# A change to a kernel

A Trainium2 kernel in raw Bass. Each change is traced through the code before it is run; then its result is given, and at the end why.

## The inputs

From the reference program:

~~~python
D_MODEL = 1024
BATCH = 1
SEQ = 1024
DEPTH = 2
DEC_BATCH = 8
DEC_SEQ = 4
PAST_LEN = 2048
PAGE_SIZE = 128
N_MIXERS = 4
GROUP_W = D_MODEL // N_MIXERS
HEAD_DIM = 64
N_HEADS = GROUP_W // HEAD_DIM
CONV_W = 3
DIL_PAIRS = ((128, 1), (512, 4), (2048, 16))
DIL_BLOCK = 128
MAX_WINDOW = 2048
DSA_TOPK = 256
DSA_QBLOCK = 128
IDX_HEADS = 4
IDX_DIM = 32
CHUNK = 128
GMLP_GROUPS = 4
ROPE_THETA = 500000.0
ROPE_FRAC = 4
D_FF = -(-8 * D_MODEL // (3 * 256)) * 256
EPS = 1e-6
SPLIT_SIZES = (GROUP_W,) * 9 + (IDX_HEADS * IDX_DIM, IDX_DIM, IDX_HEADS) + (GROUP_W,) * 2
PROJ_COLS = sum(SPLIT_SIZES)
ATTN_SCALE = HEAD_DIM ** -0.5
kernel_name = "hymba_conv_dilated_dsa_gmlp_step"
_drawn_inputs = setup_inputs
def setup_inputs(seed: int = 0) -> dict:
    key = jax.random.key(seed)
    ks = jax.random.split(key, 24)
    n_pages = PAST_LEN // PAGE_SIZE
    n_pool = (5 * DEC_BATCH * n_pages) // 4
    wb = min(MAX_WINDOW, PAST_LEN)
    def nrm(k, shape, s=1.0):
        return s * jax.random.normal(k, shape, jnp.float32)
    perm = jax.random.permutation(ks[8], n_pool)
    page_table = perm[:DEC_BATCH * n_pages].reshape(DEC_BATCH, n_pages).astype(jnp.int32)
    return {
        "x_prompt": nrm(ks[0], (BATCH, SEQ, D_MODEL)),
        "x_sample": nrm(ks[1], (DEC_BATCH, DEC_SEQ, D_MODEL)),
        "cache_conv_a": nrm(ks[2], (DEPTH, DEC_BATCH, CONV_W - 1, GROUP_W)),
        "cache_k_b": nrm(ks[3], (DEPTH, DEC_BATCH, wb, N_HEADS, HEAD_DIM)),
        "cache_v_b": nrm(ks[4], (DEPTH, DEC_BATCH, wb, N_HEADS, HEAD_DIM)),
        "cache_k_c": nrm(ks[5], (DEPTH, n_pool, PAGE_SIZE, N_HEADS, HEAD_DIM)),
        "cache_v_c": nrm(ks[6], (DEPTH, n_pool, PAGE_SIZE, N_HEADS, HEAD_DIM)),
        "cache_kidx_c": nrm(ks[7], (DEPTH, n_pool, PAGE_SIZE, IDX_DIM)),
        "page_table": page_table,
        "w_in": nrm(ks[9], (DEPTH, D_MODEL, PROJ_COLS), D_MODEL ** -0.5),
        "conv_w_a": nrm(ks[10], (DEPTH, CONV_W, GROUP_W), 0.5),
        "ln_g_d": 1.0 + nrm(ks[11], (DEPTH, GROUP_W), 0.05),
        "ln_b_d": nrm(ks[12], (DEPTH, GROUP_W), 0.02),
        "w_s_d": nrm(ks[13], (DEPTH, GMLP_GROUPS, CHUNK, CHUNK), CHUNK ** -0.5),
        "b_s_d": 1.0 + nrm(ks[14], (DEPTH, GMLP_GROUPS, CHUNK), 0.1),
        "w_o": nrm(ks[15], (DEPTH, D_MODEL, D_MODEL), D_MODEL ** -0.5),
        "w_gate": nrm(ks[16], (DEPTH, D_MODEL, D_FF), D_MODEL ** -0.5),
        "w_up": nrm(ks[17], (DEPTH, D_MODEL, D_FF), D_MODEL ** -0.5),
        "w_down": nrm(ks[18], (DEPTH, D_FF, D_MODEL), D_FF ** -0.5),
        "g_pre_mix": 1.0 + nrm(ks[19], (DEPTH, D_MODEL), 0.05),
        "g_post_mix": 1.0 + nrm(ks[20], (DEPTH, D_MODEL), 0.05),
        "g_pre_ffn": 1.0 + nrm(ks[21], (DEPTH, D_MODEL), 0.05),
        "g_post_ffn": 1.0 + nrm(ks[22], (DEPTH, D_MODEL), 0.05),
    }
def setup_inputs(seed=0):
    import zlib
    import numpy as np
    out = dict(_drawn_inputs(seed))
    spreads = {}
    factors = {'ln_b_d': 2.872}
    for name, (base, spread) in spreads.items():
        noise = np.random.default_rng([zlib.crc32(name.encode()), seed]).standard_normal(out[name].shape)
        drawn = base * np.exp(spread * noise) if base else spread * noise
        out[name] = __import__('jax').numpy.asarray(drawn.astype(out[name].dtype))
    for name, factor in factors.items():
        out[name] = (out[name] * factor).astype(out[name].dtype)
    return out
~~~

## The kernel

This version passes the check below. Parts that the changes do not touch are left out, as marked.

~~~python
from contextlib import ExitStack, contextmanager
import numpy as np
import concourse.bass as bass
from concourse import mybir
ALU = mybir.AluOpType
ACT = mybir.ActivationFunctionType
AX = mybir.AxisListType
F32 = mybir.dt.float32
BF16 = mybir.dt.bfloat16
I32 = mybir.dt.int32
F32R = mybir.dt.float32r
P = 128
D = 1024
DEPTH = 2
SEQ = 1024
DB, DT = 8, 4
PAST = 2048
PAGE = 128
PAGES = PAST // PAGE
POOL_PAGES = 5 * DB * PAGES // 4
# ... lines 21 to 32 left out
KC = D // P
FC = FF // P
NS = DB * DT
TILES = SEQ // P + 1
PT = SEQ // P
T = SEQ + NS
TH = T // 3
NBANK = 8
C_AH, C_AB, C_AC, C_BQ, C_BK, C_BV, C_CQ, C_CK, C_CV = (i * GW for i in range(9))
C_IX = 9 * GW
IXW = IXH * IXD + IXD + IXH
C_DU = C_IX + IXW
C_DV = C_DU + GW
PROJ = C_DV + GW
FAR_TILES = (PAST - 512) // 16 * DT // P
NEAR_TILES = 512 // P
BT = FAR_TILES + NEAR_TILES
CT = PAGES
BLOCKS = [[(C_IX, IXW)], [(C_CV, GW)], [(C_CQ, GW)], [(C_CK, GW)], [(C_DV, GW)], [(C_AH, P), (C_AC, P)], [(C_AH + P, P), (C_AC + P, P)],
          [(C_BQ, GW)], [(C_BK, GW)], [(C_BV, GW)], [(C_AB, GW)], [(C_DU, GW)]]
KIN = PAST // 512 * DB * P
PAGES_AT = 170720
EARLY_END = PAGES_AT + 4 * (KIN + 2 * KC * GW + P + NS + P + NS + 4 * len(SLOTS))
# ... lines 56 to 61 stand in the diff
    return slice(n * P, n * P + tok(n))
def log_count(gap):
    m = np.zeros(gap.shape, np.float32)
    for window, dil in ((128, 1), (512, 4), (2048, 16)):
        m += (gap >= 0) & (gap <= window) & (gap % dil == 0)
    return np.where(m > 0, np.log(np.maximum(m, 1)), NEG).astype(np.float32)
def constants():
    i = np.arange(P)
    out = {}
    out["ident"] = np.eye(P, dtype=np.float32)
    out["bias_b"] = log_count(SEQ - P + i[:, None] - np.arange(SEQ)[None, :]) / np.float32(SCALE)
    out["causal"] = np.where(i[None, :] <= i[:, None], 0, NEG).astype(np.float32)
    out["tril_t"] = (i[:, None] <= i[None, :]).astype(np.float32)
    r = np.arange(NS)
    b, t = r // DT, r % DT
    row = np.arange(P)
    hb, hh, ht = row // 32 + 4 * (row // 16 % 2), row // DT % NH, row % DT
    far = np.arange(FAR_TILES * P)
    far = far // DT * 16 + far % DT
# ... lines 81 to 104 left out
    pos = np.zeros((TILES, P), np.float32)
# ... lines 106 to 119 left out
def program(nc, io):
    nc.disable_value_cache = True
    with ExitStack() as es:
# ... lines 123 to 142 left out
        c.ps = es.enter_context(nc.psum_tensor("ps", [P, NBANK, 512], F32))
# ... lines 144 to 147 left out
        c.rope_h = sb("rope_h", [P, TILES, HD // 2])
        c.rope_i = sb("rope_i", [P, TILES, IXD // 2])
        c.page_rows, c.rows_next = sb("page_rows", [P, DB * PAGES // 4], I32), sb("rows_next", [P, DB * PAGES // 4], I32)
# ... lines 151 to 171 left out
def load_x(c, st):
    nc, io, ps, xT, hT = c.nc, c.io, c.ps, c.xT, c.hT
    PIECES = ((0, 3), (3, 6), (6, TILES))
    at = lambda p_: slice(PIECES[p_][0] * P, min(PIECES[p_][1] * P, T))
    wide = lambda p_: at(p_).stop - at(p_).start
    xt = nc.alloc_sbuf_tensor_at("x_tok", [P, TILES, D], F32, offset=c.m_at)
# ... lines 178 to 180 left out
    page_step, places, tables = sb("page_step", [P, 1]), sb("places", [1, DB * PAGES]), sb("tables", [1, DB * PAGES], I32)
# ... lines 182 to 184 left out
    x_in = [s(f"in{n}") for n in range(TILES)]
# ... lines 186 to 189 left out
    with nc.Block() as block:
        @block.sync
        def _(sp):
            sp.dma_start(tables[:, :], io["page_table"].rearrange("b p -> (b p)").rearrange("(o n) -> o n", o=1)).then_inc(table_in, 16)
            sp.dma_start(page_step[:, :], io["page_step"]).then_inc(table_in, 16)
            sp.dma_start(c.ident[:, :], io["ident"]).then_inc(ident_in, 16)
            for n in range(TILES):
                src = io["x_prompt"][0, n * P:n * P + P, :] if n < PT else io["x_sample"].rearrange("b t d -> (b t) d")
                sp.dma_start(xt[:tok(n), n, :], src).then_inc(x_in[n], 16)
            sp.dma_start(g, gain(io["g_pre_mix"], 0)).then_inc(g_in, 16)
            load_columns(c, sp, 0, 0)
            load_columns(c, sp, 1, 0)
            load_index_constants(c, sp)
            sp.dma_start(c.rope_h[:, :, :], io["rope_h"].rearrange("p (n w) -> p n w", n=TILES)).then_inc(rope_in, 16)
            sp.dma_start(c.rope_i[:, :, :], io["rope_i"].rearrange("p (n w) -> p n w", n=TILES)).then_inc(rope_in, 16)
            for p_, (_, end) in enumerate(PIECES):
                sp.wait_ge(kept_1, end)
                sp.wait_ge(kept_2, end)
                sp.dma_start(c.xpark.rearrange("p (k t) -> p k t", k=KC)[:, :, at(p_)], xT[:, :, at(p_)]).then_inc(c.x_parked if p_ < 2 else c.x_last_parked, 16)
            sp.wait_ge(g_in, 16)
            sp.wait_ge(rope_in, 32)
        @block.gpsimd
        def _(pool):
# ... lines 213 to 219 stand in the diff
            def turn(*tiles):
                for n in tiles:
                    m = tok(n)
                    pe.wait_ge(x_in[n], 16)
                    for half in range(2):
                        i = 2 * n + half
                        if i >= NB_TURN:
                            j = i - NB_TURN
                            pe.wait_ge(kept_2 if j % 2 else kept_1, j // 2 + 1)
                        for q in range(4):
                            k = 4 * half + q
                            ins = pe.transpose(ps[:, i % NB_TURN, q * P:q * P + m], xt[:m, n, k * P:(k + 1) * P], c.ident[:m, :m])
                        ins.then_inc(turned, 1)
            def total(p_):
                if p_:
                    pe.wait_ge(rooted, p_)
                for k in range(KC):
                    pe.wait_ge(squared, KC * p_ + k + 1)
# ... lines 238 to 240 left out
            pe.matmul(ps[:, 7, 0:DB * PAGES], c.ones[0:1, :], places[:, :], start=True, stop=True).then_inc(spread, 1)
# ... lines 242 to 248 left out
        def _(act):
# ... lines 250 to 253 left out
            def keep(*tiles):
                for n in tiles:
# ... lines 256 to 281 left out
        def _(dve):
            def keep(*tiles):
                for n in tiles:
# ... lines 285 to 298 left out
            for q in range(4):
                rows = slice(32 * q, 32 * q + 32)
                dve.tensor_scalar(c.page_rows[rows, :], ps[rows, 7, 0:DB * PAGES].rearrange("p (e q) -> p e q", q=4)[:, :, q],
                                  float(PAGE // 4), page_step[rows, 0:1], ALU.mult, ALU.add).then_inc(rows_set, 1)
            dve.wait_ge(rows_set, 4)
            dve.tensor_scalar(c.rows_next[:, :], c.page_rows[:, :], (DEPTH - 1) * POOL_PAGES * PAGE // 4, None, ALU.add)
# ... lines 305 to 309 left out
def mixer_buffers(c, st):
# ... lines 311 to 316 left out
    c.v = {"b": sb("v_b", [P, TILES, GW]), "c": sb("v_c", [P, TILES, GW])}
    c.chunk = {"b": 2, "c": 4}
    c.wi = sb("wi", [P, TILES, IXH])
    c.mask_c = sb("mask_c", [P, P * PT * (PT + 1) // 2], BF16)
    c.mask_s = sb("mask_s", [NS, PAST + NS], BF16)
    c.vn = sb("vn", [P, TILES, GW])
# ... lines 323 to 326 left out
def early_buffers(c, sem):
# ... lines 328 to 339 left out
    c.ki_sem, c.const_in = [sem(f"ki_in{ch}") for ch in range(PAST // 512)], sem("ix_const_in")
# ... lines 341 to 357 left out
def gather_index_page(c, pool, i, rows):
    page_keys = c.io["cache_kidx_c"].rearrange("l g (j c) d -> (l g j) (c d)", c=4)
    ch, b = i // DB, i % DB
    e = b * (PAST // 512) + ch
    pool.indirect_dma_start(c.ki_in[:, ch, b, :], None, page_keys,
                            bass.IndirectOffsetOnAxis(ap=rows[:, e:e + 1], axis=0)).then_inc(c.ki_sem[ch], 16)
def mask_at(n):
    return slice(P * n * (n + 1) // 2, P * (n + 1) * (n + 2) // 2)
def mix_in(c, st):
    nc, io, ps, hT, l = c.nc, c.io, c.ps, c.hT, c.l
# ... lines 368 to 375 left out
    st6, mv, ln_r = sb("ln_stats", [P, TILES, 6]), sb("ln_mv", [P, TILES, 2]), sb("ln_r", [P, TILES])
# ... lines 377 to 381 left out
    w_cols = sb("wi_col", [P, 1])
    late_v, late_e = c.vn[:, :, :].rearrange("p n t -> p (n t)"), c.ext_p[:, :, :].rearrange("p k t -> p (k t)")
    relu = late_v[:, 0:2048].rearrange("p (h t) -> p h t", h=IXH)
    ixz = late_v[:, 0:1024].rearrange("p (b t) -> p b t", b=DB)
# ... lines 386 to 389 left out
    ki_t = late_e[:, 0:1024].rearrange("p (b t) -> p b t", b=DB)
# ... lines 391 to 417 left out
    proj_done, freed_act, freed_dve = s("proj_done"), s("proj_freed_act"), s("proj_freed_dve")
    rope_1, rope_2, roped = s("rope_1"), s("rope_2"), s("roped")
    tp_done, tp_freed = s("tp_done"), s("tp_freed")
    staged_out = [s(f"staged_out{i}") for i in range(NSTAGE)]
    v_out = s("v_out")
    mv_set, mv_done, ln_rooted, ln_inv, ln_1, ln_2, ln_done, stats_done = (
        s(f"ln_{n}") for n in ("set", "mv", "rooted", "inv", "1", "2", "done", "stats_done"))
    heads_done, relud, relu_used = s("ix_heads"), s("ix_relu"), s("ix_relu_used")
    names = ("zeroed", "qi4", "ixq_turned", "ixf", "ixz", "w_col", "ki_turned", "ki_copied", "s_heads", "s_relu", "s_sum",
             "s_kept", "step", "cand", "counted", "ended", "unsigned", "sel", "united", "mask")
    q = {n: s(f"ix_{n}") for n in names}
    buf_turned, buf_set, ws_turned, ws_masked, w4_made, w4_masked, gated, gate_kept = (
        s(f"side_{n}") for n in ("buf_turned", "buf_set", "ws_turned", "ws_masked", "w4_made", "w4_masked", "gated", "gate_kept"))
    tap, state_set, state_turned, state_copied, state_out = (s(f"conv_{n}") for n in ("tap", "state_set", "state_turned", "state_copied", "state_out"))
    blocks = BLOCKS
    IX, CV, CQ, CK, DV, A0, A1, BQ, BK, BV, AB, DU = range(len(blocks))
    ROWS = (IX, CV, CQ, CK, DV, BQ, BK, BV)
    loads, at_w = [], [0, 0]
# ... lines 436 to 443 stand in the diff
    first = {g: min(i for i, u in enumerate(units) if u[0] == g) for g in range(len(blocks))}
    block_end = [max(i for i, u in enumerate(units) if u[0] == g) + 1 for g in range(len(blocks))]
    roping = [i for i, (g, n, _) in enumerate(units) if g in (IX, CQ, CK, BQ, BK)]
    rope_at = {i: r for r, i in enumerate(roping)}
    NTP = len(roping)
    TURN_LAG = 4
# ... lines 450 to 458 stand in the diff
    jobs = [("step", j) for j in range(BITS)] + [("end", 0)] + [("mask", j) for j in range(len(MASKED))]
    cost = {"step": lambda j: 5000, "end": lambda j: 8000, "mask": lambda j: 500 + 4.6 * (NKS if MASKED[j] == "s" else (MASKED[j] + 1) * P)}
    ends = [sum(cost[kind](j) for kind, j in jobs[:x + 1]) for x in range(len(jobs))]
    due, done_by = -10000, {}
    for i in range(SPREAD_AT, NU):
        due += ((3500 if units[i][1] < PT else 1500) - (900 if i in rope_at else 0)) if units[i][0] in ROWS else 4300
        done_by[i] = sum(e <= due for e in ends)
    left = slice(NEXT_LEFT if l else FIRST_LEFT, T)
    wide = left.stop - left.start
    assert T0 * P <= FIRST_LEFT and T0 * P <= NEXT_LEFT
    NORM_AT = T0 - 1
    g_y, g_x, rstd_y, rstd_x = c.gains[:, 2, :], c.gains[:, 3, :], c.rstd_y[:, 0:wide], c.rstd_x[:, 0:wide]
    left_inv, left_scaled, left_x, left_sq, left_sum, left_root, left_inv_x, left_h = (
        s(f"left_{n}") for n in ("inv", "scaled", "x", "sq", "sum", "root", "inv_x", "h"))
    bank = [i % 2 if i < SPREAD_AT else (0, 1, 5, 6, 7)[(i - SPREAD_AT) % 5] for i in range(NU)]
    turn_bank = [2 if i + TURN_LAG < SPREAD_AT or r % 2 else 4 for r, i in enumerate(roping)]
    turned_before = [max((x for x in range(r) if turn_bank[x] == turn_bank[r]), default=None) for r in range(NTP)]
# ... lines 476 to 482 stand in the diff
        return sum(units[roping[x]][0] in (IX, CK, BK) for x in range(r) if x % NSTAGE == e)
    def kv_rows(name, n):
        if n < PT:
            return io["p_" + name][l][0].rearrange("s h d -> s (h d)")[n * P:(n + 1) * P]
        return io["s_" + name][l].rearrange("b t h d -> (b t) (h d)")
    def kidx_rows(n):
        return io["p_kidx_c"][l][0][n * P:(n + 1) * P] if n < PT else io["s_kidx_c"][l].rearrange("b t d -> (b t) d")
    with nc.Block() as block:
        @block.sync
        def _(sp):
            sp.dma_start(late_e[:, 1024:2048], io["own_col"]).then_inc(in_, 16)
            if l:
                sp.wait_ge(left_x, KC)
                sp.dma_start(c.xpark.rearrange("p (k t) -> p k t", k=KC)[:, :, left], c.xT[:, :, left]).then_inc(c.x_last_parked, 16)
            nv = 0
            for i, (g, n, _) in enumerate(units):
                m = tok(n)
                if g in (CV, BV):
                    wait_freed(sp, i)
                    sp.dma_start(kv_rows("v_c" if g == CV else "v_b", n), c.v["c" if g == CV else "b"][:m, n, :]).then_inc(v_out, 16)
                    nv += 1
                if i in rope_at:
                    r = rope_at[i]
                    sp.wait_ge(roped, r + 1)
                    if g == IX:
                        sp.dma_start(kidx_rows(n), stage[:m, r % NSTAGE, 4 * IXD:5 * IXD]).then_inc(staged_out[r % NSTAGE], 16)
                    elif g in (CK, BK):
# ... lines 510 to 513 left out
                if i == SPREAD_AT:
                    sp.wait_ge(q["ki_turned"], HC)
# ... lines 516 to 526 left out
                    sp.dma_start(own_step, io["own_step"]).then_inc(late_in, 16)
                if i == first[BV]:
                    sp.wait_ge(ln_done, TILES)
                    sp.dma_start(io["s_v_d"][l].rearrange("b t n -> (b t) n"), c.vn[:NS, PT, :]).then_inc(v_out, 16)
                    nv += 1
                    sp.wait_ge(state_copied, 1)
                    sp.dma_start(io["p_conv_a"][l].rearrange("b i n -> (b i) n"), state_t[0:2, :]).then_inc(state_out, 16)
                    sp.dma_start(io["s_conv_a"][l].rearrange("b i n -> (b i) n"), state_t[2:NST, :]).then_inc(state_out, 16)
            sp.wait_ge(v_out, 16 * nv)
            sp.wait_ge(state_out, 32)
            for ch in range(HC):
                sp.wait_ge(ki_sem[ch], 16 * DB)
            for e in range(NSTAGE):
                sp.wait_ge(staged_out[e], 16 * staged(NTP, e))
        @block.tensor
        def _(pe):
            def project(i):
                g, n, th = units[i]
                if i == 0 or units[i - 1][0] != g:
# ... lines 546 to 552 stand in the diff
                    if n == parts_at(g):
                        for k in range(KC):
                            pe.matmul(ps[k % 4 * NS:k % 4 * NS + NS, bank[i], GW:GW + w], hT[:, k, cols(PT)], W[:, g % 2, k, 0:w],
                                            start=(k < 4), stop=(k >= 4), skip_group_check=True)
                    if n == PT:
                        pe.wait_ge(in_, NCONST)
                        pe.wait_ge(part_kept, ROWS.index(g) + 1)
                        pe.matmul(ps[:m, bank[i], 0:w], sum_heads[:, :], part[:, 0:w], start=True, stop=True).then_inc(proj_done, 1)
                        return
                    for k in range(KC):
                        ins = pe.matmul(ps[:m, bank[i], 0:w], hT[:, k, cols(n)], W[:, g % 2, k, 0:w], start=(k == 0), stop=(k == KC - 1))
                else:
                    for k in range(KC):
                        ins = pe.matmul(ps[:, bank[i], 0:TH], W[:, g % 2, k, n * P:(n + 1) * P], hT[:, k, th * TH:(th + 1) * TH],
                                        start=(k == 0), stop=(k == KC - 1))
                ins.then_inc(proj_done, 1)
            def turn(r):
                g, n, _ = units[roping[r]]
                m = tok(n)
# ... lines 572 to 574 left out
                if g == IX:
# ... lines 576 to 578 left out
                for e, src in enumerate(srcs):
                    a = e * P
                    ins = pe.transpose(ps[:, turn_bank[r], a:a + m], src, c.ident[:m, :m])
                ins.then_inc(tp_done, 1)
            def index_heads(k):
                n, a, w = chunks[k]
                pe.wait_ge(tp_freed, n + 1)
                if k:
                    pe.wait_ge(relud, IXH * k)
                for h in range(IXH):
                    ins = pe.matmul(ps[:, 4 + h, 0:w], c.qiT[32 * h:32 * h + 32, cols(n)], c.kiT[32 * h:32 * h + 32, a:a + w], start=True, stop=True)
                ins.then_inc(heads_done, 1)
            def turn_queries():
                pe.wait_ge(q["qi4"], 1)
                for h in range(IXH):
                    ins = pe.transpose(ps[:, 3, h * NS:(h + 1) * NS], qi4[:, h, :, :].rearrange("p r d -> p (r d)"), c.ident[:NS, :NS])
                pe.wait_ge(in_, NCONST)
                pe.matmul(ps[:, 3, P:P + IXH], rep_heads[:, :], c.wi[:NS, PT, :], start=True, stop=True).then_inc(q["ixq_turned"], 1)
# ... lines 597 to 604 stand in the diff
                    ins = pe.transpose(ps[:, 4 + b // 2, a:a + P], c.ki_in[:, ch, b, :], c.ident[:, :])
                ins.then_inc(q["ki_turned"], 1)
# ... lines 607 to 616 stand in the diff
                if ch:
                    pe.wait_ge(q["s_kept"], ch)
                w = 512 if ch < HC else NS
                pe.matmul(ps[:NS, 3, 0:w], sum_heads[:, :], R[:, 0:w], start=True, stop=True).then_inc(q["s_sum"], 1)
            def new_heads():
                pe.wait_ge(q["s_relu"], HC)
                pe.matmul(ps[:, 4, 0:NS], ixf[0:32, :], c.kiT[0:32, SEQ:T], start=True, stop=True).then_inc(q["s_heads"], 1)
            def turn_const(k):
                if k == 0:
                    pe.wait_ge(late_in, NLATE)
                    for e in range(2):
                        ins = pe.transpose(ps[:, 3, e * 16:e * 16 + 16], buf[:, e * P:(e + 1) * P], c.ident[:16, :16])
                    ins.then_inc(buf_turned, 1)
                elif k == 1:
                    pe.wait_ge(buf_set, 1)
                    for g in range(4):
                        ins = pe.transpose(ps[:, 3, g * P:(g + 1) * P], ws[:, g, :], c.ident[:, :])
                    ins.then_inc(ws_turned, 1)
# ... lines 635 to 637 left out
            def gate(x):
# ... lines 639 to 643 left out
                tiles = range(2 * x, min(2 * x + 2, TILES))
                for k in range(2):
                    if tiles[0] < PT:
# ... lines 647 to 650 left out
                    pe.matmul(out, of_half, bias, start=(k == 0), stop=False, skip_group_check=True)
                for j, n in enumerate(tiles):
                    m = tok(n)
                    pe.wait_ge(ln_done, n + 1)
                    for g in range(4):
                        out = ps[64 * (g % 2):64 * (g % 2) + 64, 3, g // 2 * 2 * P + j * P:g // 2 * 2 * P + j * P + m]
                        ins = pe.matmul(out, c.vn[:m, n, g * 64:(g + 1) * 64], wT[:, g, :] if n < PT else w4[:, g, :],
                                        start=False, stop=True, skip_group_check=True)
                ins.then_inc(gated, 1)
            def turn_state():
                pe.wait_ge(w4_masked, 4)
                pe.wait_ge(state_set, 3)
                for k in range(2):
                    ins = pe.transpose(ps[:NST, 3, k * P:(k + 1) * P], state[:, k, :], c.ident[:, :])
                ins.then_inc(state_turned, 1)
            for i in range(NU):
                if i - TURN_LAG in rope_at:
                    turn(rope_at[i - TURN_LAG])
                project(i)
                if i == NORM_AT:
                    for k in range(KC):
                        pe.wait_ge(left_sq, k + 1)
                        ins = pe.matmul(ps[:, 7, 0:wide], c.ones[:, :], hT[:, k, left], start=(k == 0), stop=(k == KC - 1))
                    ins.then_inc(left_sum, 1)
                if CHUNK_AT <= i < SAMPLE_AT:
                    index_heads(i - CHUNK_AT)
# ... lines 677 to 692 stand in the diff
                if i == TAP_AT + 2:
                    turn_state()
                if 0 <= i - GATE_AT < NGATE:
                    gate(i - GATE_AT)
        @block.scalar
        def _(act):
            def unload(i):
                g, n, th = units[i]
                act.wait_ge(proj_done, i + 1)
                if g in ROWS:
                    m = tok(n)
                    if n == parts_at(g):
                        w = sum(x for _, x in blocks[g])
                        act.activation(part[:, 0:w], ps[:, bank[i], GW:GW + w], ACT.Copy).then_inc(part_kept, 1)
                    src = ps[:m, bank[i], :]
                    if i in rope_at:
                        r = rope_at[i]
                        if r >= NSTAGE:
# ... lines 711 to 713 left out
                        w = IXW if g == IX else GW
                        dst = stage[:m, r % NSTAGE, 0:w]
                    else:
                        w = GW
                        dst = c.vn[:m, n, :] if g == DV else c.v["c" if g == CV else "b"][:m, n, :]
# ... lines 719 to 744 left out
            def copy_pages(ch):
                act.wait_ge(q["ki_turned"], ch + 1)
                if ch:
                    act.wait_ge(q["s_heads"], ch)
                act.activation(ki_t[:, :, :].rearrange("p (r e) t -> p r (e t)", r=4), ps[:, 4:8, 0:2 * P], ACT.Copy).then_inc(q["ki_copied"], 1)
# ... lines 750 to 754 left out
            def unturn(r):
                g, n, _ = units[roping[r]]
# ... lines 757 to 760 left out
            def keep_gate(x):
                act.wait_ge(gated, x + 1)
                m = 2 * P if 2 * x + 1 < TILES else NS
                act.activation(c.mT[:, 6:8, 2 * x * P:2 * x * P + m], ps[:, 3, :].rearrange("p (k t) -> p k t", k=2)[:, :, 0:m],
                               ACT.Copy).then_inc(gate_kept, 1)
            def background(kind, j):
                if kind == "step":
                    count_step(j)
                elif kind == "end":
# ... lines 770 to 772 left out
                elif j:
                    make_mask(j - 1)
            def make_mask(j):
                x = MASKED[j]
                act.wait_ge(q["united"], j + 1)
                if x == "s":
                    act.activation(junk[x][:, 0:PAST].rearrange("p (h t n) -> p h t n", h=HC, t=4),
                                   score[x][:, 0:PAST].rearrange("p (h n t) -> p h t n", h=HC, t=4), ACT.Copy, bias=NEG, scale=-NEG)
                    act.activation(junk[x][:, PAST:], score[x][:, PAST:], ACT.Copy, bias=NEG, scale=-NEG).then_inc(q["mask"], 1)
                    return
                act.activation(junk[x], score[x], ACT.Copy, bias=NEG, scale=-NEG).then_inc(q["mask"], 1)
            done = 0
            for i in range(NU):
                if i - TURN_LAG in rope_at and units[i - TURN_LAG][0] != IX:
                    unturn(rope_at[i - TURN_LAG])
                if not of_dve[i]:
                    unload(i)
                if i < 3:
                    square_left(*((0, 1, 2), (3, 4), (5, 6, 7))[i])
                if i == NORM_AT:
                    root_left()
# ... lines 794 to 801 stand in the diff
                if 0 <= i - GATE_AT < NGATE:
                    keep_gate(i - GATE_AT)
                while done < done_by.get(i, 0):
                    background(*jobs[done])
                    done += 1
            while done < len(jobs):
                background(*jobs[done])
                done += 1
# ... lines 810 to 815 stand in the diff
                m = tok(n)
                pool.tensor_scalar(c.vn[:m, n, :], c.vn[:m, n, :], mv[:m, n, 0:1], ln_r[:m, n:n + 1],
                                   ALU.subtract, ALU.mult).then_inc(ln_1, 1)
            for n in range(TILES):
                m = tok(n)
                pool.wait_ge(ln_1, n + 1)
                pool.tensor_tensor(c.vn[:m, n, :], c.vn[:m, n, :], ln_g[:m], ALU.mult).then_inc(ln_2, 1)
            for n in range(TILES):
                m = tok(n)
                pool.wait_ge(ln_2, n + 1)
                pool.tensor_tensor(c.vn[:m, n, :], c.vn[:m, n, :], ln_b[:m], ALU.add).then_inc(ln_done, 1)
            for j, x in enumerate(MASKED):
                pool.wait_ge(q["sel"], j + 1)
                pool.tensor_tensor(score[x], score[x], junk[x], ALU.add).then_inc(q["united"], 1)
            for ch in range(HC):
                pool.wait_ge(ki_sem[ch], 16 * DB)
            pool.dma_reset(range(ki_sem[0].num, ki_sem[-1].num + 1))
        @block.vector
        def _(dve):
# ... lines 835 to 840 left out
            def rotate(i):
                g, n, _ = units[i]
                r = rope_at[i]
                m, e = tok(n), rope_at[i] % NSTAGE
                H, w, tab = (5, IXD, c.rope_i) if g == IX else (4, HD, c.rope_h)
# ... lines 846 to 859 left out
                if g == IX:
# ... lines 861 to 869 left out
            def unload(r):
                g, n, _ = units[roping[r]]
# ... lines 872 to 875 left out
                if n == T0:
# ... lines 877 to 885 left out
                        dve.tensor_scalar(I[:, a:a + w], relu[:, h, 0:w], c.wi[:, n, 0:1], None, ALU.mult).then_inc(relu_used, 1)
                    else:
                        dve.wait_ge(relu_used, IXH * k + h)
                        dve.scalar_tensor_tensor(out=I[:, a:a + w], in0=relu[:, h, 0:w], scalar=c.wi[:, n, h:h + 1],
                                                 in1=I[:, a:a + w], op0=ALU.mult, op1=ALU.add).then_inc(relu_used, 1)
                if a + w == (n + 1) * P:
                    dve.wait_ge(relu_used, IXH * (k + 1))
                    step(dve.tensor_tensor(I[:, n * P:], I[:, n * P:], causal[:, :], ALU.add))
            def place_queries():
                dve.wait_ge(roped, TILES)
                dve.tensor_copy(qi4[:, :, :, :], qi_tok.rearrange("p (h d) -> p h d", h=IXH).unsqueeze(2)
                                .to_broadcast([NS, IXH, 4, IXD])).then_inc(q["qi4"], 1)
                dve.wait_ge(q["ixq_turned"], 1)
                dve.tensor_copy(ixf, ps[:, 3, 0:P]).then_inc(q["ixf"], 1)
                dve.wait_ge(q["ixf"], 1)
                dve.tensor_tensor(ixz[:, :, :], ixf.unsqueeze(1).to_broadcast([P, DB, P]), own[:, :, :], ALU.mult).then_inc(q["ixz"], 1)
                for h in range(IXH):
                    ins = dve.tensor_copy(w_cols[32 * h:32 * h + 32, :], ps[32 * h:32 * h + 32, 3, P + h:P + h + 1])
# ... lines 904 to 910 stand in the diff
                    dve.tensor_scalar(R[:, 0:NS], ps[:, 4, 0:NS], 0.0, w_cols[:, 0:1], ALU.max, ALU.mult).then_inc(q["s_relu"], 1)
# ... lines 912 to 918 stand in the diff
                if ch == HC:
                    step(dve.tensor_tensor(score["s"][:, PAST:], ps[:NS, 3, 0:NS], new_ok[:, :], ALU.add))
                else:
                    dve.tensor_copy(score["s"][:, ch * 512:(ch + 1) * 512], ps[:NS, 3, :]).then_inc(q["s_kept"], 1)
            def reach(x, value, acc):
                return dve.tensor_scalar(junk[x], score[x], value, None, ALU.is_ge, ALU.add, accum_out=acc)
            def propose(k):
                proposed[0] += 1
                dve.scalar_tensor_tensor(out=cand[:, :], in0=prefix[:, :], scalar=1 << k, in1=flip[:, :],
                                         op0=ALU.bitwise_or, op1=ALU.bitwise_xor).then_inc(q["cand"], 1)
                dve.wait_ge(q["cand"], proposed[0])
            proposed = [0]
            def search_begin():
                dve.wait_ge(q["s_kept"], HC)
                for x in SLOTS:
                    step(reach(x, 0.0, count[:rows[x], at[x]]))
                step(dve.tensor_scalar(sign[:, :], count[:, :], TOPK - 0.5, 2.0, ALU.is_ge, ALU.mult))
                step(dve.tensor_scalar(sign[:, :], sign[:, :], -1.0, None, ALU.add))
# ... lines 937 to 1002 left out
            def set_const(k):
# ... lines 1004 to 1007 left out
                elif k == 1:
# ... lines 1009 to 1020 left out
            def multiply(i):
                g, e, th = units[i]
# ... lines 1023 to 1037 left out
            def background(kind, j):
                if kind == "step":
                    search_step(j)
                elif kind == "end":
# ... lines 1042 to 1056 left out
            def norm_left(*ks):
                for k in ks:
                    dve.scalar_tensor_tensor(out=hT[:, k, left], in0=c.xT[:, k, left], scalar=g_x[:, k:k + 1], in1=rstd_x,
                                             op0=ALU.mult, op1=ALU.mult).then_inc(left_h, 1)
            if l:
                new_x_left()
            dve.memset(mv[:, :, :], 1.0).then_inc(mv_set, 1)
            step(dve.memset(count[:, :], 0.0))
            dve.wait_ge(in_, NCONST)
            for n in range(TOPK // P):
                m = c.mask_c[:, mask_at(n)]
                if n:
                    dve.memset(m[:, 0:n * P], 0.0)
                dve.tensor_copy(m[:, n * P:], causal[:, :])
            dve.wait_ge(mv_set, 1)
            done = 0
            for i in range(NU):
                g, n, th = units[i]
                if i - TURN_LAG in rope_at and units[i - TURN_LAG][0] == IX:
                    unload(rope_at[i - TURN_LAG])
                if i in rope_at:
# ... lines 1078 to 1085 stand in the diff
                    dve.bn_stats(st6[:m, n, :], c.vn[:m, n, :]).then_inc(stats_done, 1)
                    dve.wait_ge(stats_done, n + 1)
                    dve.bn_aggr(mv[:m, n, :], st6[:m, n, :]).then_inc(mv_done, 1)
                if of_dve[i]:
                    multiply(i)
                if i == LN_AT + 1:
                    dve.wait_ge(ln_rooted, 1)
                    dve.reciprocal(ln_r[:, :], ln_r[:, :]).then_inc(ln_inv, 1)
                if CHUNK_AT <= i < SAMPLE_AT:
                    index_scores(i - CHUNK_AT)
# ... lines 1096 to 1108 stand in the diff
                    set_const(i - CONST_AT)
                if i == TAP_AT:
                    set_states()
                if i in (TAP_AT + 2, TAP_AT + 4):
                    taps((i - TAP_AT) // 2 - 1)
                if i == TAP_AT + 3:
                    keep_state()
                while done < done_by.get(i, 0):
                    background(*jobs[done])
                    done += 1
            while done < len(jobs):
                background(*jobs[done])
                done += 1
def attend(c, st):
    nc, io, ps, l = c.nc, c.io, c.ps, c.l
    sb = lambda name, shape, dt=F32: c.sb(name, shape, dt, stack=st)
    s = c.layer_sem
    flat, used = c.hT[:, :, :].rearrange("p k t -> p (k t)"), [0]
# ... lines 1127 to 1138 left out
    S = sb("scores", [P, 2, 2, SEQ])
# ... lines 1140 to 1152 left out
    tiles = {"b": BT, "c": CT}
    QB = 4
    qz = {x: of_h(2, DB, 32) for x in "bc"}
    SS = {x: of_h(tiles[x] * P + NS) for x in "bc"}
# ... lines 1157 to 1189 left out
        before = [j for j in range(i % NSLOT, i + 1, NSLOT)]
# ... lines 1191 to 1207 left out
    pgroups = [(x, a, min(4, tiles[x] - a)) for x in order for a in range(0, tiles[x], 4)]
# ... lines 1209 to 1275 left out
    with nc.Block() as block:
# ... lines 1277 to 1291 left out
        def _(pool):
            for i in range(2 * NK):
                which, x, ci, _, _, b = items[i]
                if x == "c":
                    e = b * len(chunks["c"]) + ci
                    wait_slot(pool, i)
                    pool.indirect_dma_start(slots[i % NSLOT], None, pages[which],
                                            bass.IndirectOffsetOnAxis(ap=c.page_rows[:, e:e + 1], axis=0)).then_inc(by_pool[i % NSLOT], 16)
# ... lines 1300 to 1304 left out
        def _(pe):
# ... lines 1306 to 1322 left out
            def values(j):
# ... lines 1324 to 1327 left out
                for t in range(n + 1):
                    for hh in range(2):
                        h = 2 * p + hh
                        pe.matmul(ps[64 * hh:64 * hh + 64, O_BANK, 0:P], c.v[x][:, t, h * HD:(h + 1) * HD], PTs[:, hh, t, :],
                                  start=(t == 0), stop=(t == n), skip_group_check=True)
# ... lines 1333 to 1347 left out
            def quad(Q, hf):
# ... lines 1349 to 1357 left out
                for hp in range(2):
                    for j in range(QB):
                        ins = pe.matmul(ps[32 * j:32 * j + 32, S_BANK, 2 * P * hf:2 * P * hf + w], qz[x][:, hp, b0 + j, :], kt[:, hf, j, hp, 0:w],
                                        start=(u == 0 and hf == 0 and hp == 0), stop=(x == "b" and u == 1 and hp == 1), skip_group_check=True)
                if u and hf and x == "c":
                    pe.wait_ge(q["rep_16"], 1)
                    pe.matmul(ps[:, S_BANK, 0:nt * P], rep_rows_16[:, :], c.mask_s[:, a * P:(a + nt) * P], start=False, stop=True,
                              skip_group_check=True).then_inc(q["qk"], 1)
# ... lines 1366 to 1392 left out
            def value_group(g):
                x, ci, a, nt, b0 = kitems[QB * g]
                u = b0 // QB
                if g in (0, NQ_C):
# ... lines 1397 to 1401 left out
                    for h in range(2):
                        pe.matmul(ps[:, S_BANK, h * GW:(h + 1) * GW], PSs[x][:NS, tiles[x], :], c.v[x][:NS, PT, :],
                                  start=(h == 0), stop=False, skip_group_check=True)
                for j in range(QB):
                    wait_loaded(pe, NK + QB * g + j)
                for t in range(nt):
                    for j in range(QB):
                        src = slots[(NK + QB * g + j) % NSLOT].rearrange("p (t n) -> p t n", t=4)
                        ins = pe.matmul(ps[32 * j:32 * j + 32, S_BANK, u * GW:(u + 1) * GW], PSs[x][:, a + t, 32 * j:32 * j + 32],
                                        src[:, t, :], start=False, stop=(ci == len(chunks[x]) - 1 and t == nt - 1), skip_group_check=True)
# ... lines 1412 to 1422 left out
            for kind, *arg in events:
                if kind == "score":
                    score(*arg)
                elif kind == "turn":
                    for b in arg:
                        turn(b)
                elif kind == "values":
                    values(*arg)
                elif kind == "keys":
                    for e in range(2):
                        turn_keys(arg[0] + e, arg[1])
                elif kind == "quad":
                    quad(*arg)
                elif kind == "new":
                    new_keys(*arg)
                elif kind == "probs":
                    turn_probs(*arg)
                elif kind == "vgroup":
                    value_group(*arg)
                elif kind == "gather":
# ... lines 1443 to 1454 left out
        def _(act):
# ... lines 1456 to 1491 left out
            for kind, *arg in events:
                if kind == "exp":
                    exps(*arg)
                elif kind == "out":
                    keep_inverse(*arg)
                elif kind == "turn":
                    for b in arg:
                        unload(b)
                elif kind == "keys":
                    copy_keys(*arg)
                elif kind == "soft":
                    soft(*arg)
                elif kind == "probs":
                    copy_probs(*arg)
        @block.vector
        def _(dve):
# ... lines 1508 to 1551 left out
            def soft(x):
                xi, N = order.index(x), tiles[x] * P
# ... lines 1554 to 1605 left out
            for kind, *arg in events:
                if kind == "score":
                    bias_scores(*arg)
                elif kind == "ask":
                    place_queries(*arg)
                elif kind == "const":
                    dve.wait_ge(q["const"], 64)
                    dve.tensor_copy(rep_rows_16[:, :], rep_rows[:, :]).then_inc(q["rep_16"], 1)
                elif kind == "rep":
                    invert(*arg)
                elif kind == "out":
                    out(*arg)
                elif kind == "keys":
                    copy_keys(*arg)
                elif kind == "spill":
                    spill(*arg)
                elif kind == "soft":
                    soft(*arg)
                elif kind == "probs":
                    copy_probs(*arg)
                elif kind == "own":
                    own_rows(*arg)
                elif kind == "gather":
# ... lines 1629 to 1631 left out
            dve.tensor_scalar(c.page_rows[:, :], c.page_rows[:, :], POOL_PAGES * PAGE // 4, None, ALU.add)
# ... lines 1633 to 1639 left out
def channel(c, st):
    nc, io, ps, l, xT, mT, hT = c.nc, c.io, c.ps, c.l, c.xT, c.mT, c.hT
# ... lines 1642 to 1645 left out
    bank = lambda b: ps[:, b, 0:TH]
# ... lines 1647 to 1677 left out
    y_halves = [(n, half) for n in range(5) for half in range(2)] + [(n, half) for half in range(2) for n in range(5, TILES)]
# ... lines 1679 to 1720 left out
    with nc.Block() as block:
# ... lines 1722 to 1931 left out
        def _(act):
# ... lines 1933 to 2028 left out
            def square_y(th, *ds):
                for d in ds:
# ... lines 2031 to 2035 left out
                    elif d >= 3:
# ... lines 2037 to 2095 left out
        def _(pool):
# ... lines 2097 to 2139 left out
            for j in range(3, NB + NL):
                rest_of_w(j)
                if not final and j > down_end[-1] + 1 and pages < DB * PAGES // 4:
                    if pages == 0:
                        pool.wait_ge(mm, fin[down_end[-1]])
                    for _ in range(4):
                        gather_index_page(c, pool, pages, c.rows_next)
                        pages += 1
            assert final or pages == DB * PAGES // 4
# ... lines 2149 to 2157 left out
        def _(dve):
# ... lines 2159 to 2186 left out
            for n, (j, th) in enumerate(seq):
# ... lines 2188 to 2202 left out
                elif p_ == 0:
# ... lines 2204 to 2300 left out
~~~

## The check

Each version is built for the chip and then run in the instruction-level simulator with its race detector on. The run must end, and the outputs must be finite and agree with the reference within bounds. A version can fail by a data race, a semaphore race, a deadlock, NaN or inf, wrong values, a read of memory that it has not written, or a refusal by the build. The simulator fills memory that was never written with NaN and refuses most reads of bytes that still belong to an earlier tile. The race detector takes semaphore waits and drains, with what follows from them, as order. Queue order serves between TensorE's matmuls and transposes, except in the row-tile case below; on another engine it does not order a compute instruction's write after an earlier compute instruction's read, whatever the distance. It also counts as data races, when nothing orders them, two engines on one PSUM bank and 32-partition quadrant, reads included; two matmuls from different row tiles of one tiling mode into one bank and quadrant; and two Pool instructions in which different Q7 cores both read or both write the same 16 partitions, the cores being counted from each operand's start partition. A wait on an engine's compute instruction covers its earlier compute instructions. Most reads of SBUF or PSUM bytes last written under another tensor's name are refused, padding included.

## Change 1, to the kernel above

~~~diff
--- before.py
+++ after.py
@@ -56,6 +56,7 @@
 GAINS_AT = 228704
 SBUF_END = 229344
 FIRST_LEFT, NEXT_LEFT = 6 * P, 2 * TH
+FIRST_GATHERS = 20
 def tok(n):
     return P if n < PT else NS
 def cols(n):
@@ -213,7 +214,7 @@
             pool.memset(c.ones[:, :], 1.0).then_inc(ones_set, 1)
             pool.memset(c.eps[:, :], EPS).then_inc(ones_set, 1)
             pool.wait_ge(rows_set, 4)
-            for i in range(DB * PAGES // 4):
+            for i in range(FIRST_GATHERS):
                 gather_index_page(c, pool, i, c.page_rows)
         @block.tensor
         def _(pe):
@@ -436,8 +437,8 @@
     for g, parts in enumerate(blocks):
         at_w[g % 2] += 16 * len(parts)
         loads.append(at_w[g % 2])
-    T0 = 5
-    units = [(g, n, 0) for tiles in (range(T0), range(T0, TILES)) for g in (IX, CV) for n in tiles]
+    T0, T1 = 5, 3
+    units = [(g, n, 0) for g, tiles in ((IX, range(T0)), (CV, range(T1)), (IX, range(T0, TILES)), (CV, range(T1, TILES))) for n in tiles]
     for g in range(CQ, len(blocks)):
         units += [(g, n, 0) for n in range(TILES)] if g in ROWS else [(g, e, th) for e in range(2) for th in range(3)]
     NU = len(units)
@@ -450,9 +451,9 @@
     chunks = [(n, a, min(512, (n + 1) * P - a)) for n in range(TOPK // P, PT) for a in range(0, (n + 1) * P, 512)]
     HC = PAST // 512
     NCONST, NLATE = 16 * 6, 16 * 12
-    CHUNK_AT = 2 * T0
+    CHUNK_AT = T0 + T1
     SAMPLE_AT = CHUNK_AT + len(chunks)
-    SPREAD_AT = SAMPLE_AT + 2 * HC + 3
+    SPREAD_AT = SAMPLE_AT + HC + 3
     BITS = 31
     CONST_AT, LN_AT, TAP_AT, GATE_AT = first[A0], first[A0] + 1, first[BQ] + 1, first[BK]
     NGATE = PT // 2 + 1
@@ -476,7 +477,7 @@
     before = [max((j for j in range(i) if bank[j] == bank[i]), default=None) for i in range(NU)]
     of_dve = [g in (AB, DU) or g in (A0, A1) and n == 1 for g, n, _ in units]
     def parts_at(g):
-        return T0 if g in (IX, CV) else 0
+        return T0 if g == IX else T1 if g == CV else 0
     def wait_freed(eng, i):
         eng.wait_ge(freed_dve if of_dve[i] else freed_act, sum(of_dve[j] == of_dve[i] for j in range(i + 1)))
     def staged(r, e):
@@ -546,7 +547,7 @@
                     pe.wait_ge(w_in[g % 2], loads[g])
                 if before[i] is not None:
                     wait_freed(pe, before[i])
-                if i >= 2 * T0:
+                if i >= T0 + T1:
                     pe.wait_ge(left_h, KC)
                 if g in ROWS:
                     m, w = tok(n), sum(x for _, x in blocks[g])
@@ -597,8 +598,10 @@
             def turn_pages(ch):
                 if ch == 0:
                     pe.wait_ge(relud, IXH * len(chunks))
-                else:
-                    pe.wait_ge(q["s_relu"], ch)
+                elif ch > 1:
+                    pe.wait_ge(q["s_relu"], ch - 1)
+                if ch:
+                    pe.wait_ge(q["ki_copied"], ch)
                 pe.wait_ge(ki_sem[ch], 16 * DB)
                 for b in range(DB):
                     a = b % 2 * P
@@ -607,10 +610,12 @@
             def sample_heads(ch):
                 pe.wait_ge(q["ki_copied"], ch + 1)
                 pe.wait_ge(q["ixz"], 1)
+                if ch:
+                    pe.wait_ge(q["s_relu"], ch)
                 for b in range(DB):
                     for r in range(4):
                         rr = slice(32 * r, 32 * r + 32)
-                        ins = pe.matmul(ps[:, 4 + r, 0:P], ixz[rr, b, :], ki_t[rr, b, :], start=(b == 0), stop=(b == DB - 1), skip_group_check=True)
+                        ins = pe.matmul(ps[:, 4 + r, 2 * P:3 * P], ixz[rr, b, :], ki_t[rr, b, :], start=(b == 0), stop=(b == DB - 1), skip_group_check=True)
                 ins.then_inc(q["s_heads"], 1)
             def sample_sum(ch):
                 pe.wait_ge(q["s_relu"], ch + 1)
@@ -677,16 +682,15 @@
                 k = i - SAMPLE_AT
                 if k == 0:
                     turn_queries()
-                if 0 <= k <= 2 * HC and k % 2 == 0:
-                    if k < 2 * HC:
-                        turn_pages(k // 2)
-                    if k:
-                        sample_sum(k // 2 - 1)
-                if 0 <= k < 2 * HC and k % 2:
-                    sample_heads(k // 2)
-                if k == 2 * HC + 1:
+                if 1 <= k <= HC:
+                    sample_heads(k - 1)
+                if 0 <= k < HC:
+                    turn_pages(k)
+                if 2 <= k <= HC + 1:
+                    sample_sum(k - 2)
+                if k == HC + 1:
                     new_heads()
-                if k == 2 * HC + 2:
+                if k == HC + 2:
                     sample_sum(HC)
                 if 0 <= i - CONST_AT < 3:
                     turn_const(i - CONST_AT)
@@ -794,8 +798,8 @@
                 if CHUNK_AT <= i < SAMPLE_AT:
                     index_relu(i - CHUNK_AT)
                 k = i - SAMPLE_AT
-                if 0 <= k < 2 * HC and k % 2 == 0:
-                    copy_pages(k // 2)
+                if 0 <= k < HC:
+                    copy_pages(k)
                 if i == LN_AT:
                     act.wait_ge(mv_done, TILES)
                     act.activation(ln_r[:, :], mv[:, :, 1], ACT.Sqrt, bias=c.eps[:, 0:1]).then_inc(ln_rooted, 1)
@@ -810,6 +814,9 @@
             make_mask(len(MASKED) - 1)
         @block.gpsimd
         def _(pool):
+            if l == 0:
+                for i in range(FIRST_GATHERS, DB * PAGES // 4):
+                    gather_index_page(c, pool, i, c.page_rows)
             pool.wait_ge(ln_inv, 1)
             pool.wait_ge(late_in, NLATE)
             for n in range(TILES):
@@ -904,7 +911,10 @@
                 ins.then_inc(q["w_col"], 1)
                 dve.wait_ge(q["w_col"], 1)
             def sample_relu(ch):
-                dve.wait_ge(q["s_heads"], ch + 1)
+                if ch + 1 < HC:
+                    dve.wait_ge(q["ki_turned"], ch + 2)
+                else:
+                    dve.wait_ge(q["s_heads"], ch + 1)
                 if ch:
                     dve.wait_ge(q["s_sum"], ch)
                 if ch == HC:
@@ -912,7 +922,7 @@
                     return
                 for r in range(4):
                     ins = dve.tensor_scalar(R.rearrange("p (g j r) -> p g j r", g=4, r=4)[:, :, :, r],
-                                            ps[:, 4 + r, 0:P].rearrange("p (g j) -> p g j", g=4), 0.0, w_cols[:, 0:1], ALU.max, ALU.mult)
+                                            ps[:, 4 + r, 2 * P:3 * P].rearrange("p (g j) -> p g j", g=4), 0.0, w_cols[:, 0:1], ALU.max, ALU.mult)
                 ins.then_inc(q["s_relu"], 1)
             def sample_keep(ch):
                 dve.wait_ge(q["s_sum"], ch + 1)
@@ -1078,8 +1088,7 @@
                     rotate(i)
                 if i == NORM_AT + 1:
                     invert_left()
-                if i in (NORM_AT + 2, NORM_AT + 3):
-                    norm_left(*range(4 * (i - NORM_AT - 2), 4 * (i - NORM_AT - 1)))
+                    norm_left(*range(KC))
                 if g == DV:
                     m = tok(n)
                     wait_freed(dve, i)
@@ -1096,13 +1105,11 @@
                 k = i - SAMPLE_AT
                 if k == 0:
                     place_queries()
-                if 2 <= k <= 2 * HC and k % 2 == 0:
-                    sample_keep(k // 2 - 1)
-                if 0 <= k < 2 * HC and k % 2:
-                    sample_relu(k // 2)
-                if k == 2 * HC + 1:
-                    sample_relu(HC)
-                if k == 2 * HC + 2:
+                if 2 <= k <= HC + 1:
+                    sample_keep(k - 2)
+                if 1 <= k <= HC + 1:
+                    sample_relu(k - 1)
+                if k == HC + 2:
                     sample_keep(HC)
                     search_begin()
                 if 0 <= i - CONST_AT < 3:
~~~

### Trace

1. The hunks in order:
 - `FIRST_GATHERS = 20` is added.
 - The first Pool block issues 20 gathers, not 32.
 - `units` is split by `T0, T1 = 5, 3`.
 - `CHUNK_AT = T0 + T1`, and `SPREAD_AT` uses `HC`, not `2 * HC`.
 - `parts_at` returns T1 for CV.
 - The `left_h` wait starts at i = 8.
 - `turn_pages` waits on `s_relu` ch-1 and `ki_copied` ch.
 - `sample_heads` waits on `s_relu` ch and writes columns 256:384 of banks 4-7.
 - The PE schedule puts heads(k-1), turn(k) and sum(k-2) in one step.
 - ACT runs `copy_pages(k)` every step.
 - Pool issues gathers 20..31 at layer 0 in `mix_in`.
 - `sample_relu` waits on `ki_turned` ch+2 when ch < 3, and reads columns 256:384.
 - `norm_left(*range(KC))` moves to step NORM_AT + 1.
 - The DVE schedule becomes keep(k-2), relu(k-1).

2. Gathers. Index i = 20 gives ch = 2, b = 4, and i = 31 gives ch = 3, b = 7. Together with 0..19, each `ki_sem[ch]` still gets 8 increments of 16 = 128, which is what `pe.wait_ge(ki_sem[ch], 16 * DB)` asks. At l = 1 the previous layer's `channel` issues all 32 from `rows_next`, and the new loop is guarded by `if l == 0`. `page_rows` is read in `mix_in`, while its update by DVE comes in `attend`. The SP and Pool waits on `ki_sem` at the end of `mix_in` put the gathers before it. The counts agree.

3. Unit order. Units 0-4 are IX 0-4, 5-7 are CV 0-2, 8-11 are IX 5-8, and 12-17 are CV 3-8; CQ starts at 18. The parts product falls at unit 8 for IX and unit 12 for CV. `part_kept` thus reaches 1 before unit 11 asks for 1, and 2 before unit 17 asks for 2. Tiles below 5 end at column 640, under FIRST_LEFT = 768, so units 0-7 need no left columns. Units from 8 wait for `left_h` = 8. No miscount here.

4. Chunks. n = 2, 3 give one each and n = 4..7 two each, so 10 chunks: SAMPLE_AT = 18 and SPREAD_AT = 18 + 4 + 3 = 25. IX tile 5 is unit 8, turned at step 12, and its first chunk (k = 4) is at step 12, after `turn`. Tile 7 is unit 10, turned at 14, and its chunks are at 16 and 17. `pe.wait_ge(tp_freed, n + 1)` guards each.

5. norm_left. At i = 5 `invert_left()` is directly followed by `norm_left`, which reads `rstd_x` on the same engine. Is the reciprocal's write waited for? The body of `invert_left` is left out, so whether it ends in a wait cannot be told. Previously the work of step 6, a CV unit now, lay between in program order. This stays open and the verdict does not lean on it.

6. PE order in the sample phase (k = i - 18). k=0: turn(0). k=1: heads(0), turn(1). k=2: heads(1), turn(2), sum(0). k=3: heads(2), turn(3), sum(1). k=4: heads(3), sum(2). k=5: sum(3), new_heads. k=6: sum(4).

7. Is there a circular wait? turn(1) needs `ki_copied` 1, given by copy(0) at ACT k=0. relu(0) needs `ki_turned` 2, given by turn(1). heads(1) needs `ki_copied` 2 and `s_relu` 1. sum(0) needs `s_relu` 1. DVE at k=2 does keep(0) on `s_sum` 1, then relu(1) on `ki_turned` 3, already past in PE order. At the end relu(3) takes `s_heads` 4. The chain advances without a cycle.

8. PE against DVE on banks 4-7. relu(0) starts after `ki_turned` 2, which follows heads(0) and turn(1) on PE, where MATMULs complete in program order. The next PE writes there are heads(1), behind `pe.wait_ge(q["s_relu"], ch)` with ch = 1. PE is therefore off the banks while DVE reads. PE against ACT: heads(1) waits `ki_copied` 2, and turn(2) follows it. This pair is closed too.

9. ACT against DVE on the same banks. `copy_pages(1)` runs
 `act.wait_ge(q["ki_turned"], ch + 1)`, i.e. 2, and `act.wait_ge(q["s_heads"], ch)`, i.e. 1, then reads `ps[:, 4:8, 0:2 * P]`. `sample_relu(0)` runs `dve.wait_ge(q["ki_turned"], ch + 2)`, also 2, then reads `ps[:, 4 + r, 2 * P:3 * P]` for r = 0..3. Both reads are released by the same increment, and cover all 128 partitions of banks 4-7. The columns differ (0:256 and 256:384), but each bank is 512 fp32 columns, so the bank is shared. The Trainium skill's PSUM page says that ScalarE-read with VectorE-read in one bank and quadrant raises PSUM_COLLISION even at disjoint columns.

10. Does another wait order the two? copy(1) does not wait on `s_relu`. turn(1) waits only on `ki_copied` 1 and `ki_sem[1]`, since `elif ch > 1` skips it, so nothing carries relu(0) into copy(1). In the other direction, relu(0) sees `ki_turned` 2 and nothing of `ki_copied` 2. At step i = 19 (a CQ tile) ACT does `unload(19)` before `copy_pages(1)`, and DVE does `rotate(19)` before relu(0). A rotate of unit 19 can depend on ACT's unload of it, but that precedes the copy. The later consumer heads(1) waits for both, which orders them before itself and not against each other.

11. Middle and last trips. copy(2) needs `ki_turned` 3 and `s_heads` 2; relu(1) needs `ki_turned` 3 and `s_sum` 1. Of the relus, turn(2) had waited only for `s_relu` 1, i.e. relu(0). The pair copy(2)/relu(1) is open as well, and so is copy(3)/relu(2). relu(3) has no copy beside it. Before the change the cycle of turn, copy, heads and relu was serial, because turn(ch) waited for `s_relu` ch.

12. Other buffers. `ki_t` is rewritten by copy(1) after `s_heads` 1, so heads(0) has read it. `R` is rewritten by relu(1) after `s_sum` 1. new_heads writes bank 4 after `s_relu` 4, and units in banks 5-7 start at i = 26, past sum(4). These hold.

13. Weighing. Waits, counts and values come out consistent, and both colliding accesses are reads, so no wrong value need arise by ordinary ordering. The ACT copy of page chunk ch+1 and the DVE relu of chunk ch are unordered on banks 4-7, three times per layer, on every schedule. The forecast is a race report for a PSUM bank conflict, first at copy(1) against relu(0) in layer 0. The unseen end of `invert_left` could only add a race of the same class, at an earlier step.

Verdict before the run: it fails with a data race (chance of passing: 7 in 100).

### Result

The version failed with a data race.

~~~text
PsumBankConflict: PSUM bank conflict (core 0): Activation READ(ps) and the earlier DVE READ(ps) both use PSUM bank 4, partitions 0-31, and nothing orders them: the earlier instruction is DVE instruction #179 and engine Activation is only synchronized with DVE instructions through #170.
Prior Instruction I-3106 : DVE TensorScalarPtr wait:S[ix_ki_turned_0]>=2 out=[dt.float32@vn_0_set+1152:[[2304, 128], [4, 128]]] in=[dt.float32@ps_set+2304:[[4096, 128], [1, 128]], 0, dt.float32@wi_col_0_set:[[1, 128], [1, 1]]] op0=AluOpType.max reverse0=False op1=AluOpType.mult reverse1=False apply_transpose=False is_tensor_scalar_addr=False is_scalar_tensor_tensor=False is_tensor_tensor_scan=False negate_second_output=False 
Current Instruction I-2274 : ACT Activation wait:S[ix_s_heads_0]>=1 out=[dt.float32@ext_p_0_set:[[2052, 128], [1, 1024]]] in=[dt.float32@ps_set+2048:[[4096, 128], [512, 4], [1, 256]], 0, 1, 0] func=ActivationFunctionType.Copy  update:S[ix_ki_copied_0]++1
~~~

## Trying a fix

Steps 9 and 10 found this fault. DVE #179, waiting for `ix_ki_turned_0` >= 2, is `sample_relu(0)` at `ps` offset 2304; Activation I-2274, at 2048, is `copy_pages(1)`. Its update, `ki_copied` 2, must precede that relu, likewise for the later pairs in step 11.

~~~diff
--- before.py
+++ after.py
@@ -913,5 +913,5 @@
             def sample_relu(ch):
                 if ch + 1 < HC:
-                    dve.wait_ge(q["ki_turned"], ch + 2)
+                    dve.wait_ge(q["ki_copied"], ch + 2)
                 else:
                     dve.wait_ge(q["s_heads"], ch + 1)
~~~

Each copy waits for `s_heads` ch and `ki_turned` ch + 1, so its increment carries both to the relu of the chunk before. The next heads still wait for copy and relu. No cycle appears: copy(ch + 1) needs heads(ch) and turn(ch + 1), which need only relu(ch - 1). The last relu keeps `s_heads`. What remains is a fault hidden behind the first stop, in left-out lines or the second layer. Chance of passing: 85 in 100.

The patched version passed the check.

The run confirms that the patched line leaves no race or deadlock that the check finds; the patched version was not run on a chip. It cures the fault and gives up only the overlap of copy(ch + 1) with relu(ch). "must precede" is too strong: the opposite order would also serve. "Each copy waits for `s_heads` ch" does not hold for chunk 0, whose copy waits only for `ki_turned` 1. "need only relu(ch - 1)" omits `ki_copied`, `ki_sem` and `ixz`.

## Why change 1 failed

The deciding rule, in the message and on the Trainium skill's PSUM page, is that two engines on one bank and quadrant must be ordered, reads and disjoint columns included. Before the change, `sample_relu` waited for `s_heads`, which followed `ki_copied`, and `turn_pages(ch)` waited for `s_relu` ch before the next copy.

A chip would be harmed if the reads overlap: the skill page measured PSUM_COLLISION, status 1004, and mostly wrong data for ScalarE and VectorE reads together. This kernel was not run on one.

The trace in hindsight. The forecast was right, and by the true cause. Step 9 decided it, and step 10 ruled out any other order.

Step 12 is false in one number: "units in banks 5-7 start at i = 26". With SPREAD_AT = 25, i = 25 takes bank 0, i = 26 bank 1 and i = 27 bank 5. The conclusion there is unaffected.

Step 5 left open the end of `invert_left`, which is not printed. The patched version keeps `norm_left` in the same place and passes, so the checker finds no race there. The further pairs of step 11, copy(2)/relu(1) and copy(3)/relu(2), are not named by the message but follow from the same waits, and the patched version orders all three.

To carry over. When a serial PSUM pipeline is overlapped by moving one product to other columns of the same banks, list every two engines that touch each bank and 32-partition quadrant, readers too, and check that each pair of their accesses is ordered. Two reads released by the same semaphore value are not ordered by it.
